# A change to a kernel

A Trainium2 kernel in raw Bass. Each change is traced through the code before it is run; then its result is given, and at the end why.

## The inputs

From the reference program:

~~~python
D_MODEL = 1024
BATCH = 1
SEQ = 256
DEPTH = 2
DEC_BATCH = 8
DEC_SEQ = 8
PAST_LEN = 2048
PAGE_SIZE = 128
HEAD_DIM = 64
N_HEADS = 8
N_KV_HEADS = 2
GROUP = N_HEADS // N_KV_HEADS
ATTN_DIM = N_HEADS * HEAD_DIM
KV_DIM = N_KV_HEADS * HEAD_DIM
WINDOW = 128
ATTN_SCALE = HEAD_DIM ** -0.5
CONV_DIM = 256
CONV_WIDTH = 3
N_MEM = 256
MEM_HEADS = 4
MEM_DIM = MEM_HEADS * HEAD_DIM
N_BRANCH = 3
IN_DIM = ATTN_DIM + 2 * KV_DIM + 3 * CONV_DIM + MEM_DIM + N_BRANCH * D_MODEL
D_FF = 2816
N_EXPERTS = 8
TOP_K = 2
N_DENSE = (DEPTH + 1) // 2
N_MOE = DEPTH // 2
ALPHA = (2 * DEPTH) ** 0.25
BETA = (8 * DEPTH) ** -0.25
LN_EPS = 1e-5
kernel_name = "hybrid_swa_sink_shortconv_memxattn_moe_deepnorm_step"
~~~

The reference program's inputs, by name, type and shape:

~~~text
x_prompt: float32 [1, 256, 1024]
x_sample: float32 [8, 8, 1024]
mem_prompt: float32 [1, 256, 1024]
cache_win_k: float32 [2, 8, 128, 2, 64]
cache_win_v: float32 [2, 8, 128, 2, 64]
cache_conv: float32 [2, 8, 2, 256]
cache_mem_k: float32 [2, 8, 256, 4, 64]
cache_mem_v: float32 [2, 8, 256, 4, 64]
w_in: float32 [2, 1024, 4864]
conv_w: float32 [2, 3, 256]
sink: float32 [2, 8]
p_attn: float32 [2, 512, 1024]
p_conv: float32 [2, 256, 1024]
p_mem: float32 [2, 256, 1024]
w_o: float32 [2, 1024, 1024]
w_mem_k: float32 [2, 1024, 256]
w_mem_v: float32 [2, 1024, 256]
ln1_g: float32 [2, 1024]
ln1_b: float32 [2, 1024]
ln2_g: float32 [2, 1024]
ln2_b: float32 [2, 1024]
ffn_w_gate: float32 [1, 1024, 2816]
ffn_w_up: float32 [1, 1024, 2816]
ffn_w_down: float32 [1, 2816, 1024]
router_w: float32 [1, 1024, 8]
router_b: float32 [1, 8]
exp_w_gate: float32 [1, 8, 1024, 2816]
exp_w_up: float32 [1, 8, 1024, 2816]
exp_w_down: float32 [1, 8, 2816, 1024]
~~~

## The kernel

This version passes the check below. Parts that the changes do not touch are left out, as marked.

~~~python
from contextlib import ExitStack
import concourse.bass as bass
from concourse import mybir
F32 = mybir.dt.float32
F32R = mybir.dt.float32r
BF16 = mybir.dt.bfloat16
I32 = mybir.dt.int32
U32 = mybir.dt.uint32
ALU = mybir.AluOpType
ACT = mybir.ActivationFunctionType
AX = mybir.AxisListType.X
P = 128
D = 1024
# ... lines 14 to 26 left out
NE = 8
ROUNDS = 3
PAIRS = NE // 2
UNIT = 2048
RING = 6
HI_RING = 3
HALVES = (slice(0, UNIT // 2), slice(UNIT // 2, UNIT))
RING_MOE = 11
# ... lines 35 to 37 left out
TILES = ((0, 128), (128, 128), (256, 64))
# ... lines 39 to 49 left out
STREAM = layer_units(0)[:1] + MEM_UNITS + layer_units(0)[1:] + ffn_units() + layer_units(1)
N_DENSE = len(STREAM)
UNIT_OF = {u: n for n, u in enumerate(STREAM)}
HIDDEN = [(512 * h, min(512, FF - 512 * h)) for h in range(6)]
# ... lines 54 to 56 left out
        at, width = HIDDEN[h]
# ... lines 58 to 61 left out
EXPERT = matrix_units("g", 0, 1) + matrix_units("u", 0, 1)
# ... lines 63 to 67 left out
NX = len(EXPERT)
NPAIR = 2 * NX
assert NPAIR % RING_MOE == 0 and NPAIR % HI_RING == 0
MOE_FIRST = RING_MOE - 3
LDX_STEP = 16 * NPAIR // RING_MOE
def halves_of(unit):
    return [h for h in range(6) if unit[1] <= HIDDEN[h][0] < unit[1] + unit[2]]
FIRST_UNIT = {(k, h): min(n for n, u in enumerate(EXPERT) if u[0] == k and h in halves_of(u)) for k in "gu" for h in range(6)}
LAST_UNIT = {(k, h): max(n for n, u in enumerate(EXPERT) if u[0] == k and h in halves_of(u)) for k in "gu" for h in range(6)}
HID_TILE = (0, 4, 0, 4, 8, 12)
SILU_AT = {2: 0, 6: 1, 12: 2, 18: 3, 24: 4, 27: 5}
# ... lines 79 to 91 stand in the diff
for _n, _u in enumerate(STREAM):
    if _n > 0:
        _at[_n % RING] += 32 if _u[0] == "pattn" else 16
    LD_VALUE.append(_at[_n % RING])
LD_BASE = list(_at)
JOBS = [("pmem", 0), ("pmem", 1), ("smem", 0), ("smem", 1),
        ("pwin", (0, 0)), ("pwin", (0, 1)), ("pwin", (1, 0)), ("pwin", (1, 1)), ("swin", 0)]
NJ = len(JOBS)
# ... lines 100 to 109 left out
    after = {0: [], 1: [("event", "memk", 0, 0)], 3: []}
# ... lines 111 to 120 left out
        after[w].sort(key=lambda x: 3 if x[0] == "event" and x[1] != "probs" else order[x[0]])
# ... lines 122 to 130 left out
    elif _u[0] in ("pconv", "pmem"):
# ... lines 132 to 146 left out
def build_trunk(nc, A, O):
    with ExitStack() as ctx:
        base = (nc.sbuf_base + 63) // 64 * 64
        end = nc.sbuf_usable_end
        place = {"at": base}
        def at(name, shape, dt, offset):
            words = 1
            for s in shape[1:]:
                words *= s
            assert offset + 4 * words <= end, (name, offset + 4 * words - end)
            return nc.alloc_sbuf_tensor_at(name, shape, dt, offset=offset)
# ... lines 158 to 164 left out
        def sem(name):
            return ctx.enter_context(nc.semaphore(name))
# ... lines 167 to 220 left out
        mem_kT_at = place["at"]
# ... lines 222 to 227 left out
        xstage = at("xstage", [P, 3, D], F32, mix_at)
        mstage = at("mstage", [P, 2, D], F32, mix_at + 12288)
# ... lines 230 to 232 left out
        vstage = at("vstage", [76, P], F32, mix_at + 40960)
        hTh = at("hTh", [P, 22, T], F32R, mix_at)
        hTl = at("hTl", [P, 22, T], F32R, mix_at + 4 * 22 * T)
# ... lines 236 to 241 stand in the diff
        xel = take("xel", [P, KD, 2 * P], F32R)
        acc = take("acc", [P, 3, D])
# ... lines 244 to 249 stand in the diff
        logit = take("logit", [P, 3, NE])
        top = take("top", [P, 3, 8])
        topi = take("topi", [P, 3, 8], U32)
        topf = take("topf", [P, 3, 8])
        pair = take("pair", [P, 3, 4])
        oh1 = take("oh1", [P, 3, NE])
        oh2 = take("oh2", [P, 3, NE])
        chosen = take("chosen", [P, 3, NE])
        posm = take("posm", [P, 3, NE])
# ... lines 259 to 262 left out
        total_i = take("total_i", [P, 1], I32)
        rb = take("rb", [NE, 1])
        moe_end = place["at"]
        place["at"] = small_at
        chosenb = take("chosenb", [P, 3, NE], BF16)
# ... lines 268 to 270 left out
        cnt = take("cnt", [P, 4])
        assert place["at"] <= small_at + 256
        ones = at("ones", [P, P], BF16, uout_at)
        rank_of = at("rank_of", [P, P], BF16, uout_at + 256)
# ... lines 275 to 280 stand in the diff
        yout = at("yout", [P, 3, D], F32, scratch_at)
        junk = at("junk", [P, 3, D], F32, scratch_at + 4 * 3 * D)
        ext_at = end - 4 * UNIT * (RING_MOE - RING)
        ext_at -= ext_at % 64
# ... lines 285 to 290 stand in the diff
                         for s in range(RING, RING_MOE)]
        ps = ctx.enter_context(nc.psum_tensor("ps", [P, 8, 512], F32))
        ps_sc = ps[:, 4:6, :].rearrange("p b (s w) -> p (b s) w", w=256)
        ps_tr = ps[:, 6:8, :]
        MEAN, VAR = 4, 5
        ld = [sem(f"loaded{s}") for s in range(RING_MOE)]
        hi_done = sem("hi_done")
        lo_done = sem("lo_done")
        unit_done = sem("unit_done")
# ... lines 300 to 329 left out
        pv_mm = sem("pv_mm")
        o_hi = sem("o_hi")
# ... lines 332 to 362 left out
        rt_total = sem("rt_total")
        xt_mm = sem("xt_mm")
        xt_hi = sem("xt_hi")
# ... lines 366 to 373 stand in the diff
        xe_hi = sem("xe_hi")
        xe_lo = sem("xe_lo")
        e_silu = sem("e_silu")
        e_h = sem("e_h")
        e_tr = sem("e_tr")
        e_hi = sem("e_hi")
# ... lines 380 to 385 stand in the diff
        gc_hi = sem("gc_hi")
        gcur_done = sem("gcur_done")
# ... lines 388 to 396 left out
        pchain = sem("pchain")
# ... lines 398 to 405 left out
        def wait_out(eng, l, tile):
            unit, last, mids = OUT_SIGNAL[tile]
            if last:
                eng.wait_ge(unit_done, UNIT_OF[layer_units(l)[unit]] + 1)
# ... lines 410 to 459 left out
        def _(sp):
            for t in range(2):
                sp.dma_start(xstage[:, t, :], A["x_prompt"][0, 128 * t:128 * t + 128, :]).then_inc(ld_x[t], 16)
            sp.dma_start(xstage[0:64, 2, :], A["x_sample"].rearrange("b t d -> (b t) d")).then_inc(ld_x[2], 16)
            for h in range(2):
                ks = slice(4 * h, 4 * h + 4)
                sp.dma_start(tiled(raw[0], 256)[:, ks], unit_source(STREAM[0])[:, ks]).then_inc(ld_first[h], 16)
            for n, u in enumerate(STREAM):
                if n == 0:
                    continue
                if n == 1:
                    for t in range(2):
                        sp.dma_start(mstage[:, t, :], A["mem_prompt"][0, 128 * t:128 * t + 128, :]).then_inc(ld_mem, 16)
                s = n % RING
                if n >= RING:
                    sp.wait_ge(unit_done, n - RING + 1)
                if u[0] == "pattn":
                    rows = A["p_attn"][u[1]].rearrange("(a g d) n -> a d g n", a=2, g=4)
                    for a in range(2):
                        sp.dma_start(tiled(raw[s], 512)[64 * a:64 * a + 64],
                                     rows[a, :, :, 512 * u[2]:512 * u[2] + 512]).then_inc(ld[s], 16)
                else:
                    src = unit_source(u)
                    sp.dma_start(tiled(raw[s], src.shape[2]), src).then_inc(ld[s], 16)
            def expert(e):
                return slice(e, e + 1) if isinstance(e, int) else bass.ds(e, 1)
            def expert_unit(e, m):
                unit = EXPERT[m % NX]
                s = (m + MOE_FIRST) % RING_MOE
                if unit[0] == "d":
                    i = unit[1]
                    src = A["exp_w_down"][0][expert(e), 256 * i:256 * i + 256, :]
                    sp.dma_start(tiled(raw_moe[s], D), src.rearrange("o (k p) n -> p (o k) n", p=P)).then_inc(ld[s], 16)
                    return
                kind, at, width, k, nk = unit
                src = A["exp_w_gate" if kind == "g" else "exp_w_up"][0][expert(e), P * k:P * (k + nk), at:at + width]
# ... lines 496 to 502 stand in the diff
            sp.wait_ge(tr_mm, 2 * N_EVENTS)
            for m in range(2):
# ... lines 505 to 510 stand in the diff
            with sp.Fori(0, loops) as before:
                pair_of_experts(before + 1, before)
            pair_of_experts(loops + 1, loops)
            pair_of_experts(loops + 2, loops + 1, final=True)
            sp.wait_ge(unit_done, loops * NPAIR + (N_DENSE + 3 * NPAIR - RING_MOE + 5))
            for buf, name in ((gain, "ln2_g"), (shift, "ln2_b")):
                sp.dma_start(buf[:, :], A[name][1:2, :].to_broadcast([P, D])).then_inc(ld_gb, 16)
            for t, (t0, tn) in enumerate(TILES):
                sp.wait_ge(fin_cp, t + 1)
                dst = (O["y_prompt"][0, t0:t0 + tn, :] if t < 2
                       else O["y_sample"].rearrange("b t d -> (b t) d"))
                sp.dma_start(dst, yout[0:tn, t, :]).then_inc(dma_y, 16)
            sp.wait_ge(dma_y, 16 * 3)
        @block.gpsimd
        def _(pool):
            steps = [0]
            def link(ins):
                steps[0] += 1
                ins.then_inc(pchain, 1)
                pool.wait_ge(pchain, steps[0])
# ... lines 531 to 533 left out
            pool.memset(mean_of[:, :], 1.0 / D).then_inc(const, 1)
# ... lines 535 to 573 left out
            for l in range(2):
                e0, j0 = l * N_EVENTS, l * NJ
                if l == 1:
                    pool.wait_ge(unit_done, UNIT_OF[("fd", 0, NBLK - 1)] + 1)
# ... lines 578 to 589 left out
                pool.wait_ge(pv_mm, j0 + 3)
# ... lines 591 to 603 left out
                if l == 0:
                    pool.wait_ge(tr_mm, e0 + EVENT_NO[("wink", 0, 0)] + 1)
                    load_mem_k(1, 0)
# ... lines 607 to 625 stand in the diff
        def _(act):
            def hi(n):
                if n >= N_DENSE:
                    hi_moe(0, n - N_DENSE)
                    return
                act.wait_ge(ld[n % RING], LD_VALUE[n])
                if n >= HI_RING:
                    act.wait_ge(unit_done, n - HI_RING + 1)
                act.activation(high[n % HI_RING][:, :], raw[n % RING][:, :], ACT.Copy).then_inc(hi_done, 1)
            def hi_moe(step, m):
                s = (m + MOE_FIRST) % RING_MOE
                act.wait_ge(ld[s], step * LDX_STEP + (LD_BASE[s] + 16 * (m // RING_MOE + 1)))
                act.wait_ge(unit_done, step * NPAIR + (N_DENSE + m - HI_RING + 1))
                act.activation(high[(N_DENSE + m) % HI_RING][:, :], raw_moe[s][:, :], ACT.Copy).then_inc(hi_done, 1)
            def start_part(k):
                act.wait_ge(start_tr, k + 1)
                bank, t, f = START[k]
                t0, tn = TILES[t]
                src = ps[:, bank, :].rearrange("p (f t) -> p f t", t=P)[:, :, 0:tn]
                act.activation((xh if k < X_STARTS else mTh)[:, f:f + 4, t0:t0 + tn], src, ACT.Copy).then_inc(start_hi, 1)
            for h, done in ((0, first_hi), (1, hi_done)):
# ... lines 647 to 649 left out
                act.activation(high[0][:, HALVES[h]], raw[0][:, HALVES[h]], ACT.Copy).then_inc(done, 1)
            hi(1)
            act.wait_ge(const, CONSTS)
            def memory():
                for k in range(X_STARTS, len(START)):
                    start_part(k)
                for n, u in enumerate(MEM_UNITS):
                    hi(UNIT_OF[u] + AHEAD)
                    if n in (1, 2):
                        l = n - 1
                        act.wait_ge(mkT_tr, l + 1)
                        act.activation(mkT[:, l, :, :], ps[:, 4 + l, :].rearrange("p (a m) -> p a m", m=256),
                                       ACT.Copy).then_inc(mkT_cp, 1)
            def event_copy(l, e):
                kind, g, r = e
                act.wait_ge(tr_mm, l * N_EVENTS + EVENT_NO[e] + 1)
                if kind == "memk":
                    act.activation(mem_kT[:, 2 * r:2 * r + 2, :, :],
                                   ps_tr[:, :, :].rearrange("p b (a m) -> p b a m", m=256), ACT.Copy).then_inc(tr_cp, 1)
                elif kind == "kvtok":
# ... lines 670 to 673 left out
                    act.activation(uext[:, :, NP + 2:].rearrange("p f (b t) -> p f b t", t=TS + 2)[:, :, :, 0:2],
                                   ps_tr[:, 0, 384:416].rearrange("p (f b r) -> p f b r", f=2, r=2),
                                   ACT.Copy).then_inc(tr_cp, 1)
# ... lines 677 to 761 left out
            def mixer(l):
                units = layer_units(l)
                for i, u in enumerate(units):
                    n = UNIT_OF[u]
                    hi(n + AHEAD)
                    if u[0] == "z":
                        z_copy(l, 2 * u[2])
                        z_copy(l, 2 * u[2] + 1)
                        if u[2] == 7:
                            act.wait_ge(conv_done, l + 1)
                            act.activation(och[:, :, :], hbc[:, 4:6, :], ACT.Copy).then_inc(och_done, 1)
# ... lines 773 to 781 left out
                    if u[0] == "pattn":
                        for f in range(4 * u[2], 4 * u[2] + 4):
                            act.wait_ge(merge_done, l * len(MERGES) + MERGE_NO[("pattn", f)] + 1)
                            act.activation(xh[:, f, :], merged[:, f, :], ACT.Copy, scale=0.5).then_inc(mh_done, 1)
            mixer(0)
            layer_norm(0, True, 0)
            for i in range(NBLK):
                for half in range(2):
                    hi(UNIT_OF[("fg" if half == 0 else "fu", 0, i)] + AHEAD)
                    if half == 0 and i >= 1:
                        act.wait_ge(ff_h, i)
                        act.activation(hTh[:, 2 * i - 2:2 * i, :], hfull[:, (i - 1) % 2, :, :], ACT.Copy).then_inc(ff_hi, 1)
                    if half == 1:
                        act.wait_ge(unit_done, UNIT_OF[("fg", 0, i)] + 1)
                        if i >= 2:
                            act.wait_ge(ff_h, i - 1)
                        act.activation(silu[:, i % 2, :, :], ps[:, 4 * (i % 2):4 * (i % 2) + 2, 0:T], ACT.Silu).then_inc(ff_silu, 1)
            act.wait_ge(ff_h, NBLK)
# ... lines 800 to 805 stand in the diff
            def xtok_hi(k):
                t, half = k % 3, slice(512 * (k // 3), 512 * (k // 3) + 512)
                act.wait_ge(xt_mm, k + 1)
                if t < 2:
                    act.activation(xtokh[:, t, half], ps[:, XT_BANK[k], :], ACT.Copy).then_inc(xt_hi, 1)
                else:
                    act.activation(xsam[:, half], ps[:, XT_BANK[k], :], ACT.Copy).then_inc(xt_hi, 1)
            def gathered(first, c, bank=7):
                act.wait_ge(gath_mm, first + (c + 1))
                act.activation(xeh[:, 2 * c:2 * c + 2, :], ps[:, bank, :].rearrange("p (f s) -> p f s", s=2 * P),
                               ACT.Copy).then_inc(xe_hi, 1)
            def hidden_hi(at, h):
                tiles = HIDDEN[h][1] // P
                act.wait_ge(e_tr, at + (h + 1))
                act.activation(heh[:, HID_TILE[h]:HID_TILE[h] + tiles, :],
                               ps[:, 6, 0:P * tiles].rearrange("p (f s) -> p f s", s=P), ACT.Copy).then_inc(e_hi, 1)
            act.wait_ge(rt_mm, 1)
            act.wait_ge(ld_const, CONST_LOADS + 32)
            act.activation(logitT[:, :], ps[0:NE, 0, 0:T], ACT.Identity, bias=rb[:, 0:1]).then_inc(rt_bias, 1)
# ... lines 825 to 827 left out
            act.activation(pair[:, :, 1:2], pair[:, :, 0:1], ACT.Exp).then_inc(rt_exp, 1)
            def residual(k):
                half = slice(512 * (k // 3), 512 * (k // 3) + 512)
                act.wait_ge(xt_lo, k + 1)
                act.activation(acc[:, k % 3, half], ps[:, XT_BANK[k], :], ACT.Copy, scale=ALPHA).then_inc(acc_cp, 1)
# ... lines 833 to 839 left out
            act.activation(row_f[:, 2:3], eps[:, 0:1], ACT.Copy).then_inc(e_silu, 1)
            def pair_of_experts(step, before=0, first=False, final=False):
                act.activation(row_f[:, 3:4], eps[:, 0:1], ACT.Silu)
                for m in range(NPAIR):
                    j, n = divmod(m, NX)
                    if not final or m + AHEAD < NPAIR:
# ... lines 846 to 849 left out
                                       ACT.Silu).then_inc(e_silu, 1)
                    if n - 1 in TURN_AFTER:
# ... lines 852 to 860 stand in the diff
            act.wait_ge(rt_total, 1)
            loops = act.value_load(total_i[0:1, 0:1], min_val=PAIRS - 3, max_val=ROUNDS * PAIRS - 3)
            with act.Fori(0, loops) as before:
                pair_of_experts(before + 1, before)
            pair_of_experts(loops + 1, loops)
            pair_of_experts(loops + 2, loops + 1, final=True)
            act.activation(row_f[:, 2:3], eps[:, 0:1], ACT.Sqrt)
            def total_of(t):
                act.wait_ge(acc_done, 2 * t + 2)
                act.activation(yout[:, t, :], acc[:, t, :], ACT.Copy, accum_out=stat[:, t, 0:1]).then_inc(sum_done, 1)
            def deviation(t):
# ... lines 872 to 875 left out
                act.activation(stat[:, t, 3:4], stat[:, t, 2:3], ACT.Sqrt, scale=1.0 / D, bias=eps[:, 0:1]).then_inc(sdev_done, 1)
# ... lines 877 to 883 left out
        def _(dve):
            links = [0]
            def link(ins):
                links[0] += 1
                ins.then_inc(chain, 1)
                dve.wait_ge(chain, links[0])
            def lo_moe(step, m):
                s = (m + MOE_FIRST) % RING_MOE
                dve.wait_ge(hi_done, step * NPAIR + (N_DENSE + m + 1))
                dve.tensor_tensor(low_moe[s][:, :], raw_moe[s][:, :],
                                  high[(N_DENSE + m) % HI_RING][:, :].bitcast(F32), ALU.subtract).then_inc(lo_done, 1)
            def lo(n):
# ... lines 896 to 899 left out
                dve.tensor_tensor(low[n % RING][:, :], raw[n % RING][:, :],
                                  high[n % HI_RING][:, :].bitcast(F32), ALU.subtract).then_inc(lo_done, 1)
            def start_part(k):
                bank, t, f = START[k]
                t0, tn = TILES[t]
# ... lines 905 to 907 left out
                dve.tensor_tensor(low_part[:, f:f + 4, t0:t0 + tn], src,
                                  high_part[:, f:f + 4, t0:t0 + tn].bitcast(F32), ALU.subtract).then_inc(start_lo, 1)
# ... lines 910 to 916 left out
            def masks():
# ... lines 918 to 922 left out
                for bg in range(2):
                    first, last_key = row_f[:, 2:3], row_f[:, 3:4]
# ... lines 925 to 1118 left out
            for k, f in enumerate((4, 5, 6, 7, 0, 1, 2, 3)):
                if k < KD - 1:
                    dve.wait_ge(down_mm, k + 1)
                else:
                    dve.wait_ge(unit_done, UNIT_OF[("fd", 0, NBLK - 1)] + 1)
                dve.scalar_tensor_tensor(x[:, f, :], x[:, f, :], ALPHA, ps[:, f, 0:T], ALU.mult, ALU.add).then_inc(resid, 1)
# ... lines 1125 to 1130 left out
            def xtok_lo(k):
                t, half = k % 3, slice(512 * (k // 3), 512 * (k // 3) + 512)
                dve.wait_ge(xt_hi, k + 1)
                if t < 2:
                    dve.tensor_tensor(xtokl[:, t, half], ps[:, XT_BANK[k], :], xtokh[:, t, half].bitcast(F32),
                                      ALU.subtract).then_inc(xt_lo, 1)
                else:
                    dve.tensor_tensor(xsam[64:128, half], ps[64:128, XT_BANK[k], :], xsam[64:128, half].bitcast(F32),
                                      ALU.subtract).then_inc(xt_lo, 1)
# ... lines 1140 to 1144 left out
            dve.tensor_tensor(pair[:, :, 0:1], top[:, :, 1:2], top[:, :, 0:1], ALU.subtract).then_inc(rt_diff, 1)
# ... lines 1146 to 1149 left out
            experts = iota_f[:, 0:NE].unsqueeze(1).to_broadcast([P, 3, NE])
            wide = lambda a: a.to_broadcast([P, 3, NE])
# ... lines 1152 to 1154 left out
            dve.tensor_copy(chosenb[:, :, :], chosen[:, :, :]).then_inc(rt_sel, 1)
# ... lines 1156 to 1159 left out
            for k in range(ROUNDS):
                last = dve.tensor_scalar(pos[:, :, NE * k:NE * k + NE], posm[:, :, :], 65536.0 - 128.0 * k, None, ALU.add)
            link(last)
            def one_hot(step):
                dve.tensor_copy(pcur[:, :, :], pos[:, :, bass.ds(step * 2, 2)]).then_inc(pc_done, 1)
                dve.wait_ge(pc_done, step + 1)
                slots = iota_f[:, :].unsqueeze(1).unsqueeze(1).to_broadcast([P, 3, 2, P])
                dve.tensor_tensor(onehot[:, :, :, :], slots, pcur[:, :, :].unsqueeze(3).to_broadcast([P, 3, 2, P]),
# ... lines 1168 to 1176 stand in the diff
                dve.wait_ge(xe_hi, first + (c + 1))
                dve.tensor_tensor(xel[:, 2 * c:2 * c + 2, :], ps[:, bank, :].rearrange("p (f s) -> p f s", s=2 * P),
                                  xeh[:, 2 * c:2 * c + 2, :].bitcast(F32), ALU.subtract).then_inc(xe_lo, 1)
# ... lines 1180 to 1182 left out
            link(dve.tensor_reduce(cnt[:, 0:1], ps[:, 1, 56:64], AX, ALU.max))
            link(dve.tensor_scalar(cnt[:, 1:2], cnt[:, 0:1], 128.0, float(PAIRS), ALU.is_gt, ALU.mult))
# ... lines 1185 to 1187 left out
            dve.tensor_copy(total_i[:, :], cnt[:, 3:4]).then_inc(rt_total, 1)
# ... lines 1189 to 1193 left out
            link(dve.tensor_scalar(pair[:, :, 2:3], pair[:, :, 1:2], 1.0, None, ALU.add))
            link(dve.reciprocal(pair[:, :, 2:3], pair[:, :, 2:3]))
            link(dve.tensor_tensor(pair[:, :, 3:4], pair[:, :, 1:2], pair[:, :, 2:3], ALU.mult))
            dve.tensor_tensor(oh1[:, :, :], oh1[:, :, :], wide(pair[:, :, 2:3]), ALU.mult)
            link(dve.tensor_tensor(oh2[:, :, :], oh2[:, :, :], wide(pair[:, :, 3:4]), ALU.mult))
# ... lines 1199 to 1216 stand in the diff
                    j, n = divmod(m, NX)
                    at = step * 12 + 6 * j
                    for h in MULT_AT.get(n, ()):
                        width = HIDDEN[h][1]
                        dve.wait_ge(e_silu, at + (h + 2))
# ... lines 1222 to 1235 stand in the diff
                        lo_moe(step, m + AHEAD)
                    if n - 1 in TURN_AFTER:
# ... lines 1238 to 1248 stand in the diff
            dve.wait_ge(rt_total, 1)
            loops = dve.value_load(total_i[0:1, 0:1], min_val=PAIRS - 3, max_val=ROUNDS * PAIRS - 3)
            with dve.Fori(0, loops) as before:
                pair_of_experts(before + 1, before)
            pair_of_experts(loops + 1, loops)
            pair_of_experts(loops + 2, loops + 1, final=True)
            def last_add(g):
                half = slice(512 * (g % 2), 512 * (g % 2) + 512)
                dve.wait_ge(fin_mm, g + 1)
                dve.tensor_tensor(acc[:, g // 2, half], acc[:, g // 2, half], ps[:, 2 + g, :], ALU.add).then_inc(acc_done, 1)
            def minus_mean(t):
                dve.wait_ge(sum_done, t + 1)
                dve.tensor_scalar(stat[:, t, 1:2], stat[:, t, 0:1], -1.0 / D, None, ALU.mult).then_inc(mean_done, 1)
# ... lines 1262 to 1286 left out
        def _(pe):
# ... lines 1288 to 1294 left out
            def start_part(k):
                bank, t, f0 = START[k]
                tn = TILES[t][1]
# ... lines 1298 to 1583 left out
            def token_major(k):
                t0, tn = TILES[k % 3]
# ... lines 1586 to 1616 left out
            def slots_of(j):
                for t, (t0, tn) in enumerate(TILES):
                    last = pe.transpose(ps[:, SLOT_BANK[j], t0:t0 + tn], onehot[0:tn, t, j, :].bitcast(F32), ident[0:tn, 0:tn])
                last.then_inc(slot_mm, 1)
            def gates_of():
# ... lines 1622 to 1625 left out
                last.then_inc(slot_mm, 1)
            def scatter(out, g, j, first, last):
                half = slice(512 * (g % 2), 512 * (g % 2) + 512)
                tokens = slot[:, j, P * (g // 2):P * (g // 2) + P]
                pe.matmul(out, tokens, ygh[:, j, half], start=first, stop=False)
                return pe.matmul(out, tokens, ygl[:, j, half], start=False, stop=last)
# ... lines 1632 to 1638 left out
            def pair_of_experts(step, before=0, first=False, final=False):
                for m in range(NPAIR):
                    j, n = divmod(m, NX)
                    at = step * 12 + 6 * j
                    unit = EXPERT[n]
                    pe.wait_ge(lo_done, step * NPAIR + (N_DENSE + m + 1))
                    wh, wl = high[(N_DENSE + m) % HI_RING], low_moe[(m + MOE_FIRST) % RING_MOE]
                    if unit[0] == "d":
                        i = unit[1]
# ... lines 1648 to 1654 stand in the diff
                                c = slice(D * k + 512 * half, D * k + 512 * half + 512)
                                out = ps[:, half, :]
                                pe.matmul(out, heh[:, tile, :], wh[:, c], start=i == 0 and k == 0, stop=False)
                                pe.matmul(out, heh[:, tile, :], wl[:, c], start=False, stop=False)
                                last = pe.matmul(out, hel[:, tile, :], wh[:, c], start=False, stop=i == NBLK - 1 and k == 1)
                    else:
# ... lines 1661 to 1664 left out
                        for k in range(k0, k0 + nk):
                            if j == 0 and n < 4 and k % 2 == 0:
                                pe.wait_ge(xe_lo, step * 4 + (k // 2 + 1))
                            for h in halves_of(unit):
                                wide = HIDDEN[h][1]
                                c = slice(width * (k - k0) + HIDDEN[h][0] - col, width * (k - k0) + HIDDEN[h][0] - col + wide)
                                out = ps[:, (2 if kind == "g" else 4) + h % 2, 0:wide]
                                slots = slice(P * j, P * j + P)
                                pe.matmul(out, xeh[:, k, slots], wh[:, c], start=k == 0, stop=False)
                                pe.matmul(out, xeh[:, k, slots], wl[:, c], start=False, stop=False)
                                last = pe.matmul(out, xel[:, k, slots], wh[:, c], start=False, stop=k == KD - 1)
                    last.then_inc(unit_done, 1)
                    if n in TURN_AFTER:
# ... lines 1678 to 1712 stand in the diff
                        elif c == 2:
                            pe.wait_ge(e_h, at + 6)
                        else:
                            pe.wait_ge(xe_lo, step * 4 + 5)
                        gather(c, GATHER_BANK[c])
            pair_of_experts(0, first=True)
            pe.wait_ge(rt_total, 1)
            loops = pe.value_load(total_i[0:1, 0:1], min_val=PAIRS - 3, max_val=ROUNDS * PAIRS - 3)
            with pe.Fori(0, loops) as before:
                pair_of_experts(before + 1, before)
            pair_of_experts(loops + 1, loops)
# ... lines 1724 to 1733 stand in the diff
        "cache_mem_v", "w_in", "conv_w", "sink", "p_attn", "p_conv", "p_mem", "w_o", "w_mem_k", "w_mem_v",
        "ln1_g", "ln1_b", "ln2_g", "ln2_b", "ffn_w_gate", "ffn_w_up", "ffn_w_down", "router_w", "router_b",
        "exp_w_gate", "exp_w_up", "exp_w_down"]
# ... lines 1737 to 1742 left out
def kernel(**inputs):
# ... lines 1744 to 1749 left out
    for name in _INS:
        a = _np.ascontiguousarray(inputs[name])
        arrays[f"in_{name}_dram"] = a
        A[name] = nc.dram_tensor(f"in_{name}_dram", a.shape, _mybir.dt.from_np(a.dtype), kind="ExternalInput").ap()
# ... lines 1754 to 1758 left out
~~~

## The check

Each version is built for the chip and then run in the instruction-level simulator with its race detector on. The run must end, and the outputs must be finite and agree with the reference within bounds. A version can fail by a data race, a semaphore race, a deadlock, NaN or inf, wrong values, a read of memory that it has not written, or a refusal by the build. The simulator fills memory that was never written with NaN and refuses most reads of bytes that still belong to an earlier tile.

## Change 1, to the kernel above

~~~diff
--- before.py
+++ after.py
@@ -79,13 +79,12 @@
 MULT_AT = {4: (0,), 8: (1,), 14: (2,), 20: (3,), 26: (4,), 28: (5,)}
 TURN_AFTER = {5: 0, 9: 1, 15: 2, 21: 3, 27: 4, 29: 5}
 GATHER_AFTER = {28: 0, 29: 1, 30: 2, 31: 3}
-SCATTER_AFTER = {n: n for n in range(6)}
 SLOTS_AFTER = {6: 0, 7: 1}
 GATES_AFTER = 8
-SCATTER_BANK = (7, 0, 1, 7, 0, 1)
 SLOT_BANK = (7, 6)
 GATHER_BANK = (7, 3, 4, 7)
 ONE_HOT_AT = 14
+ROW_AT = {26 + 4 * i: i for i in range(6)}
 for (_k, _h), _n in LAST_UNIT.items():
     assert all(n > _n for n, hs in (SILU_AT.items() if _k == "g" else [(n, x) for n, xs in MULT_AT.items() for x in xs]) if hs == _h)
 LD_VALUE, _at = [], [0] * RING_MOE
@@ -236,6 +235,7 @@
         silu = at("silu", [P, 2, 2, T], F32, mix_at + 8 * 22 * T)
         hfull = at("hfull", [P, 2, 2, T], F32, mix_at + 8 * 22 * T + 16 * T)
         place["at"] = scratch_at
+        rows_at = place["at"]
         xtokh = take("xtokh", [P, 2, D], F32R)
         xtokl = take("xtokl", [P, 2, D], F32R)
         xsam = take("xsam", [P, D], F32R)
@@ -244,6 +244,7 @@
         heh = take("heh", [P, 14, P], F32R)
         hel = take("hel", [P, 14, P], F32R)
         sil = take("sil", [P, 2, 512])
+        ygh_at = place["at"]
         ygh = take("ygh", [P, 2, D], F32R)
         ygl = take("ygl", [P, 2, D], F32R)
         slot = take("slot", [P, 2, 3 * P], F32R)
@@ -275,6 +276,12 @@
         rank_sam = at("rank_sam", [64, P], BF16, uout_at + 512)
         rw = at("rw", [P, KD, NE], F32, uout_at + 768)
         place["at"] = moe_end
+        yraw = [nc.alloc_sbuf_tensor_at(f"yraw{j}", [P, D], F32, offset=ygh_at + 4 * D * j) for j in range(2)]
+        place_tmp, place_row, share = top[:, :, 0:2], top[:, :, 2:4], top[:, :, 4:6]
+        place_idx, rank_e, limit = topi[:, :, 0:2], chosen, cnt[:, 0:1]
+        row_at = [rows_at + 4 * D * i for i in range(5)] + [rows_at]
+        rows = [nc.alloc_sbuf_tensor_at(f"rows{i}", [P, D], F32, offset=o) for i, o in enumerate(row_at)]
+        ybuf = nc.dram_tensor("ybuf", (ROUNDS * NE * P, D), F32).ap()
         xeh = at("xeh", [P, KD, 2 * P], F32R, x_at)
         onehot = at("onehot", [P, 3, 2, P], F32R, mean_of_at)
         logitT = at("logitT", [NE, T], F32, std_at)
@@ -285,6 +292,7 @@
         assert place["at"] <= ext_at, place["at"] - ext_at
         raw_moe = raw + [at(f"raw{s}", [P, UNIT], F32, ext_at + 4 * UNIT * (s - RING))
                          for s in range(RING, RING_MOE)]
+        zeros = at("zeros", [P, UNIT], F32, mem_kT_at)
         gain = at("gain", [P, D], F32, ring_at + 4 * UNIT)
         shift = at("shift", [P, D], F32, ring_at + 4 * UNIT + 4 * D)
         low_moe = low + [at(f"low{s}", [P, UNIT], F32R, ext_at + 4 * UNIT * (s - RING))
@@ -366,8 +374,6 @@
         xt_lo = sem("xt_lo")
         acc_cp = sem("acc_cp")
         oh_done = sem("oh_done")
-        scat_mm = sem("scat_mm")
-        scat_cp = sem("scat_cp")
         slot_mm = sem("slot_mm")
         slot_cp = sem("slot_cp")
         gath_mm = sem("gath_mm")
@@ -380,6 +386,12 @@
         e_lo = sem("e_lo")
         y_hi = sem("y_hi")
         y_lo = sem("y_lo")
+        y_out = sem("y_out")
+        y_stored = sem("y_stored")
+        y_blank = sem("y_blank")
+        placed = sem("placed")
+        row_ld = [sem(f"row_ld{i}") for i in range(6)]
+        row_used = sem("row_used")
         fin_mm = sem("fin_mm")
         fin_g = sem("fin_g")
         gc_done = sem("gc_done")
@@ -496,7 +508,15 @@
                 sp.dma_start(tiled(raw_moe[s], width), src.rearrange("o (k p) n -> p (o k) n", p=P)).then_inc(ld[s], 16)
             def pair_of_experts(step, before=0, first=False, final=False):
                 experts = [(step * 2 + i) % NE for i in range(3)]
+                def store(j, rows_of):
+                    sp.dma_start(ybuf[rows_of, :], yraw[j][:, :]).then_inc(y_stored, 16)
                 for m in range(2, NPAIR if final else NPAIR + 2):
+                    if m == NX + RING_MOE + 2 and not final:
+                        sp.wait_ge(y_out, step * 2 + 2)
+                        store(0, slice(0, P) if first else bass.ds(before * 256 + 256, P))
+                    if m == RING_MOE + 2 and not first:
+                        sp.wait_ge(y_out, before * 2 + 3)
+                        store(1, bass.ds(before * 256 + P, P))
                     sp.wait_ge(unit_done, step * NPAIR + (N_DENSE - RING_MOE + m + 1))
                     expert_unit(experts[m // NX], m)
             sp.wait_ge(pv_mm, 2 * NJ)
@@ -505,6 +525,7 @@
                 expert_unit(0, m)
             sp.wait_ge(unit_done, N_DENSE)
             sp.wait_ge(dma_mid, 16 * (8 + 20 * 2))
+            sp.wait_ge(y_blank, 16 * ROUNDS * NE // 2)
             pair_of_experts(0, first=True)
             sp.wait_ge(rt_total, 1)
             loops = sp.value_load(total_i[0:1, 0:1], min_val=PAIRS - 3, max_val=ROUNDS * PAIRS - 3)
@@ -607,19 +628,39 @@
                     pool.wait_ge(pv_mm, j0 + 4)
                     load_mem_v(1, 0)
                 pool.wait_ge(dma_mid, 16 * (8 + 20 * (l + 1)))
+                if l == 0:
+                    pool.wait_ge(pv_mm, NJ)
+                    link(pool.memset(zeros[:, :], 0.0))
+                    for i in range(ROUNDS * NE // 2):
+                        pool.dma_start(ybuf[2 * P * i:2 * P * i + 2 * P, :].rearrange("(p r) n -> p (r n)", p=P),
+                                       zeros[:, :]).then_inc(y_blank, 16)
             pool.wait_ge(unit_done, N_DENSE)
             pool.dma_start(rw[:, :, :], A["router_w"][0].rearrange("(k p) e -> p k e", p=P)).then_inc(ld_const, 16)
             pool.dma_start(rb[:, :], A["router_b"][0:1, :].rearrange("o e -> e o")).then_inc(ld_const, 16)
             link(pool.memset(ones[:, :], 1.0))
             link(pool.memset(slot[:, :, :].bitcast(F32), 0.0))
             link(pool.memset(ygh[:, :, :].bitcast(F32), 0.0))
-            pool.memset(ygl[:, :, :].bitcast(F32), 0.0).then_inc(y_lo, 1)
+            pool.memset(ygl[:, :, :].bitcast(F32), 0.0).then_inc(y_out, 1)
             pool.affine_select(out=rank_of[:, :], in_=ones[:, :], compare_op=ALU.is_gt, fill=0.0,
                                base=0, pattern=[[1, P]], channel_multiplier=-1).then_inc(const, 1)
             pool.affine_select(out=rank_sam[:, :], in_=ones[0:64, :], compare_op=ALU.is_gt, fill=0.0,
                                base=0, pattern=[[0, 2], [1, 64]], channel_multiplier=-1).then_inc(const, 1)
             pool.wait_ge(dma_mid, 16 * (8 + 20 * 2))
             pool.wait_ge(dma_out, 16 * 4)
+            pool.wait_ge(rt_total, 1)
+            loops = pool.value_load(total_i[0:1, 0:1], min_val=PAIRS - 3, max_val=ROUNDS * PAIRS - 3)
+            pool.wait_ge(y_stored, loops * 32 + 64)
+            link(pool.tensor_tensor(rb[:, :], rb[:, :], rb[:, :], ALU.subtract))
+            pool.wait_ge(xe_lo, loops * 4 + 12)
+            link(pool.tensor_tensor(rb[:, :], rb[:, :], rb[:, :], ALU.subtract))
+            pool.wait_ge(placed, 1)
+            for i in range(6):
+                t, tn = i // 2, TILES[i // 2][1]
+                if i == 5:
+                    pool.wait_ge(row_used, 1)
+                pool.indirect_dma_start(rows[i][0:tn, :], None, ybuf[:, :],
+                                        bass.IndirectOffsetOnAxis(ap=place_idx[0:tn, t, i % 2:i % 2 + 1], axis=0)
+                                        ).then_inc(row_ld[i], 16)
         CONSTS = 7
         CONST_LOADS = 18 * 16
         @block.scalar
@@ -800,6 +841,7 @@
             act.activation(hTh[:, 2 * NBLK - 2:2 * NBLK, :], hfull[:, (NBLK - 1) % 2, :, :], ACT.Copy).then_inc(ff_hi, 1)
             for i in range(NBLK):
                 hi(UNIT_OF[("fd", 0, i)] + AHEAD)
+            act.wait_ge(y_blank, 16 * ROUNDS * NE // 2)
             layer_norm(1, True, 32)
             mixer(1)
             layer_norm(2, False, 8)
@@ -852,9 +894,15 @@
                         hidden_hi(step * 12 + 6 * j, TURN_AFTER[n - 1])
                     if j == 1 and not final and n - 1 in GATHER_AFTER:
                         gathered(step * 4 + 4, GATHER_AFTER[n - 1], GATHER_BANK[GATHER_AFTER[n - 1]])
-                    if n == NX - 1:
+                    if n == NX - 1 and not final:
                         act.wait_ge(unit_done, step * NPAIR + (N_DENSE + m + 1))
-                        act.wait_ge(slot_cp, step * 3 + 3)
+                        if not first:
+                            act.wait_ge(y_stored, before * 32 + 16 * (j + 1))
+                        act.activation(yraw[j][:, :], ps[:, 0:2, :].rearrange("p b n -> p (b n)"), ACT.Copy).then_inc(y_out, 1)
+                    if n == NX - 1 and final:
+                        act.wait_ge(unit_done, step * NPAIR + (N_DENSE + m + 1))
+                        act.wait_ge(y_stored, before * 32 + 16 * (j + 1))
+                        act.wait_ge(slot_cp, 3)
                         act.activation(ygh[:, j, :], ps[:, 0:2, :].rearrange("p b n -> p (b n)"), ACT.Copy,
                                        scale=gs[:, j:j + 1]).then_inc(y_hi, 1)
             pair_of_experts(0, first=True)
@@ -1168,9 +1216,9 @@
                                   ALU.is_equal).then_inc(oh_done, 1)
             def gate_columns(step):
                 dve.tensor_copy(gcur[:, :, :], gates[:, :, bass.ds(step * 2, 2)]).then_inc(gcur_done, 1)
-                dve.wait_ge(gcur_done, step + 1)
+                dve.wait_ge(gcur_done, 1)
                 dve.tensor_copy(gsplit[:, :, :, 0], gcur[:, :, :]).then_inc(gc_hi, 1)
-                dve.wait_ge(gc_hi, step + 1)
+                dve.wait_ge(gc_hi, 1)
                 dve.tensor_tensor(gsplit[:, :, :, 1], gcur[:, :, :], gsplit[:, :, :, 0].bitcast(F32),
                                   ALU.subtract).then_inc(gc_done, 1)
             def tokens_lo(first, c, bank=7):
@@ -1199,18 +1247,38 @@
             for k in range(ROUNDS):
                 last = dve.tensor_tensor(gates[:, :, NE * k:NE * k + NE], oh1[:, :, :], oh2[:, :, :], ALU.add)
             link(last)
-            gate_columns(0)
+            def places():
+                e1 = [oh1, oh2]
+                for i in range(2):
+                    dve.tensor_copy(place_tmp[:, :, i:i + 1], topf[:, :, i:i + 1])
+                    dve.tensor_copy(share[:, :, i:i + 1], pair[:, :, 2 + i:3 + i])
+                    link(dve.tensor_tensor(rank_e[:, :, :], experts, wide(topf[:, :, i:i + 1]), ALU.is_equal))
+                    link(dve.scalar_tensor_tensor(rank_e[:, :, :], posm[:, :, :], 65536.0, rank_e[:, :, :], ALU.add, ALU.mult))
+                    link(dve.tensor_reduce(place_row[:, :, i], rank_e[:, :, :], AX, ALU.add))
+                link(dve.scalar_tensor_tensor(place_tmp[:, :, :], place_tmp[:, :, :], 128.0, place_row[:, :, :], ALU.mult, ALU.add))
+                for k in range(1, ROUNDS):
+                    link(dve.tensor_scalar(rank_e[:, :, 0:2], place_row[:, :, :], 128.0 * k, 128.0 * (NE - 1), ALU.is_ge, ALU.mult))
+                    link(dve.tensor_tensor(place_tmp[:, :, :], place_tmp[:, :, :], rank_e[:, :, 0:2], ALU.add))
+                link(dve.tensor_scalar(limit, cnt[:, 3:4], 256.0, 512.0, ALU.mult, ALU.add))
+                link(dve.tensor_scalar(place_row[:, :, :], place_tmp[:, :, :], limit, None, ALU.is_lt))
+                link(dve.tensor_tensor(share[:, :, :], share[:, :, :], place_row[:, :, :], ALU.mult))
+                link(dve.tensor_tensor(place_tmp[:, :, :], place_tmp[:, :, :], place_row[:, :, :], ALU.mult))
+                dve.tensor_copy(place_idx[:, :, :], place_tmp[:, :, :]).then_inc(placed, 1)
+            places()
+            def add_row(i):
+                t = i // 2
+                tn = TILES[t][1]
+                dve.wait_ge(row_ld[i], 16)
+                link(dve.scalar_tensor_tensor(acc[0:tn, t, :], rows[i][0:tn, :], share[0:tn, t, i % 2:i % 2 + 1], acc[0:tn, t, :],
+                                              ALU.mult, ALU.add))
+                if i == 0:
+                    dve.tensor_copy(rank_e[:, 0, 0:1], share[:, 0, 0:1]).then_inc(row_used, 1)
             def hidden_lo(at, h):
                 tiles = HIDDEN[h][1] // P
                 to = slice(HID_TILE[h], HID_TILE[h] + tiles)
                 dve.wait_ge(e_hi, at + (h + 1))
                 dve.tensor_tensor(hel[:, to, :], ps[:, 6, 0:P * tiles].rearrange("p (f s) -> p f s", s=P),
                                   heh[:, to, :].bitcast(F32), ALU.subtract).then_inc(e_lo, 1)
-            def add_back(count, g):
-                half = slice(512 * (g % 2), 512 * (g % 2) + 512)
-                dve.wait_ge(scat_mm, count + (g + 1))
-                dve.tensor_tensor(acc[:, g // 2, half], acc[:, g // 2, half], ps[:, SCATTER_BANK[g], :],
-                                  ALU.add).then_inc(scat_cp, 1)
             dve.wait_ge(acc_cp, 6)
             def pair_of_experts(step, before=0, first=False, final=False):
                 for m in range(NPAIR):
@@ -1222,14 +1290,12 @@
                         dve.wait_ge(unit_done, step * NPAIR + (N_DENSE + NX * j + LAST_UNIT["u", h] + 1))
                         dve.tensor_tensor(sil[:, h % 2, 0:width], sil[:, h % 2, 0:width], ps[:, 4 + h % 2, 0:width],
                                           ALU.mult).then_inc(e_h, 1)
-                    if j == 0 and not first and n - 1 in SCATTER_AFTER:
-                        add_back(before * 6, SCATTER_AFTER[n - 1])
-                    if j == 0 and n - 1 in SLOTS_AFTER:
+                    if j == 0 and final and n - 1 in SLOTS_AFTER:
                         i = SLOTS_AFTER[n - 1]
-                        dve.wait_ge(slot_mm, step * 3 + (i + 1))
+                        dve.wait_ge(slot_mm, i + 1)
                         dve.tensor_copy(slot[:, i, 0:T], ps[:, SLOT_BANK[i], 0:T]).then_inc(slot_cp, 1)
-                    if j == 0 and n - 1 == GATES_AFTER:
-                        dve.wait_ge(slot_mm, step * 3 + 3)
+                    if j == 0 and final and n - 1 == GATES_AFTER:
+                        dve.wait_ge(slot_mm, 3)
                         dve.tensor_reduce(gs[:, :], ps[:, 7, 0:4].rearrange("p (j c) -> p j c", c=2), AX, ALU.add
                                           ).then_inc(slot_cp, 1)
                     if not final or m + AHEAD < NPAIR:
@@ -1238,11 +1304,14 @@
                         hidden_lo(at, TURN_AFTER[n - 1])
                     if j == 1 and not final and n == ONE_HOT_AT:
                         one_hot(step + 1)
-                        gate_columns(step + 1)
+                    if j == 0 and final and n == 1:
+                        gate_columns(step)
+                    if final and m in ROW_AT:
+                        add_row(ROW_AT[m])
                     if j == 1 and not final and n - 1 in GATHER_AFTER:
                         tokens_lo(step * 4 + 4, GATHER_AFTER[n - 1], GATHER_BANK[GATHER_AFTER[n - 1]])
-                    if n == NX - 1:
-                        dve.wait_ge(y_hi, step * 2 + (j + 1))
+                    if n == NX - 1 and final:
+                        dve.wait_ge(y_hi, j + 1)
                         dve.scalar_tensor_tensor(ygl[:, j, :], ps[:, 0:2, :].rearrange("p b n -> p (b n)"), gs[:, j:j + 1],
                                                  ygh[:, j, :].bitcast(F32), ALU.mult, ALU.subtract).then_inc(y_lo, 1)
             pair_of_experts(0, first=True)
@@ -1648,7 +1717,10 @@
                         h = i // 2
                         pe.wait_ge(e_lo, at + (h + 2))
                         if i == 0:
-                            pe.wait_ge(y_lo, step * 2 + (j + 1))
+                            if final and j == 1:
+                                pe.wait_ge(y_lo, 1)
+                            else:
+                                pe.wait_ge(y_out, step * 2 + (j + 1))
                         for k in range(2):
                             tile = HID_TILE[h] + 2 * (i % 2) + k
                             for half in range(2):
@@ -1678,35 +1750,22 @@
                         h = TURN_AFTER[n]
                         pe.wait_ge(e_h, at + (h + 2))
                         pe.wait_ge(e_lo, at + (h + 1))
-                        if j == 0 and h == 1:
-                            pe.wait_ge(slot_cp, step * 3 + 2)
+                        if j == 0 and h == 1 and final:
+                            pe.wait_ge(slot_cp, 2)
                         for f in range(HIDDEN[h][1] // P):
                             last = pe.transpose(ps[:, 6, P * f:P * f + P], sil[:, h % 2, P * f:P * f + P], ident[:, :])
                         last.then_inc(e_tr, 1)
-                    if j == 0 and not first and n in SCATTER_AFTER:
-                        g = SCATTER_AFTER[n]
-                        if g == 0:
-                            pe.wait_ge(y_lo, step * 2 + 1)
-                            pe.wait_ge(xe_lo, step * 4 + 4)
-                        elif g >= 3:
-                            pe.wait_ge(scat_cp, before * 6 + (g - 2))
-                        scatter(ps[:, SCATTER_BANK[g], :], g, 0, True, False)
-                        scatter(ps[:, SCATTER_BANK[g], :], g, 1, False, True).then_inc(scat_mm, 1)
-                    if j == 0 and n in SLOTS_AFTER:
-                        if SLOTS_AFTER[n] == 0:
-                            if not first:
-                                pe.wait_ge(scat_cp, before * 6 + 6)
-                        else:
+                    if j == 0 and final and n in SLOTS_AFTER:
+                        if SLOTS_AFTER[n] == 1:
                             pe.wait_ge(e_lo, at + 2)
                         slots_of(SLOTS_AFTER[n])
-                    if j == 0 and n == GATES_AFTER:
-                        pe.wait_ge(slot_cp, step * 3 + 1)
-                        pe.wait_ge(gc_done, step + 1)
+                    if j == 0 and final and n == GATES_AFTER:
+                        pe.wait_ge(slot_cp, 1)
+                        pe.wait_ge(gc_done, 1)
                         gates_of()
                     if j == 1 and not final and n in GATHER_AFTER:
                         c = GATHER_AFTER[n]
                         if c == 0:
-                            pe.wait_ge(slot_cp, step * 3 + 3)
                             pe.wait_ge(oh_done, step + 2)
                         elif c == 1:
                             pe.wait_ge(e_silu, at + 7)
@@ -1724,10 +1783,10 @@
             pair_of_experts(loops + 2, loops + 1, final=True)
             pe.wait_ge(e_h, loops * 12 + 37)
             pe.wait_ge(e_lo, loops * 12 + 37)
-            pe.wait_ge(y_lo, loops * 2 + 6)
+            pe.wait_ge(y_lo, 1)
             for g in range(6):
                 scatter(ps[:, 2 + g, :], g, 0, True, False)
-            pe.wait_ge(y_lo, loops * 2 + 7)
+            pe.wait_ge(y_lo, 2)
             for g in range(6):
                 scatter(ps[:, 2 + g, :], g, 1, False, True).then_inc(fin_mm, 1)
 _INS = ["x_prompt", "x_sample", "mem_prompt", "cache_win_k", "cache_win_v", "cache_conv", "cache_mem_k",
~~~

### Trace

1. The hunks, in order.
   - Tables: the scatter tables go; `ROW_AT` = {26:0, 30:1, ..., 46:5} comes in.
   - Addresses: `rows_at` is the start of `xtokh`; `yraw[0..1]` lie on `ygh`; `rows[0..5]` lie on `xtokh`/`xtokl`/`xsam`, with row 5 on row 0. `place_*`, `share`, `rank_e` and `limit` are views of `top`, `topi`, `chosen` and `cnt`. `ybuf` is DRAM; `zeros` is on `mem_kT`.
   - Semaphores: `scat_*` out; `y_out`, `y_stored`, `y_blank`, `placed`, `row_ld[6]`, `row_used` in.
   - SP: two stores per pair and a wait on `y_blank`.
   - Pool: zero fill of `ybuf`, memset now signals `y_out`, six indirect reads.
   - ACT: PSUM banks 0-1 go to `yraw`, except in the final pair, which fills `ygh`.
   - DVE: `places`, `add_row`; gates and slots only in the final pair.
   - PE: in-loop scatters removed, waits renumbered.

2. Sizes. `rows` takes 5 x 4096 = 20480 bytes. `xtokh` 8192 + `xtokl` 8192 + `xsam` 4096 = 20480, so it fits exactly. `yraw` takes 8192, as `ygh` does. `mem_kT` is filled as 4 x 2 x 256 words = 8192 bytes, equal to `zeros`.

3. Zero fill. Can it hit live keys? Pool waits `pv_mm, NJ`, which follows the layer 0 attention reads. ACT waits for all 12 `y_blank` completions before `layer_norm(1...)` and `mixer(1)`, where `mem_kT` is written again. Each DMA covers 256 rows of 1024 and [128, 2048] of `zeros`. 12 x 256 = 3072 = `ROUNDS * NE * P`. SP also waits for the full count before storing. Closed.

4. `y_out` counts. The memset gives 1 and each non-final pair gives 2.
   - Pair 0: PE needs 1 for j=0 and 2 for j=1. Pair 1 needs 3 and 4.
   - Final pair, step = loops+2: PE needs 2·loops+5 for j=0; the total is 1+2(loops+2) = 2·loops+5. For j=1 it waits `y_lo, 1`, the DVE read of banks 0-1.
   - ACT's first `yraw` write follows `unit_done` of a unit for which PE had waited on the memset. Closed.

5. Removed scatter waits. Does `slots_of(0)` overwrite bank 7 too early? Its last reader is gather chunk 3. The kept `xe_lo, step * 4 + (k // 2 + 1)` reaches step*4+4 at k=6, within n<4, before n=6. `slots_of(1)` uses bank 6 after `e_lo, at + 2`. `gates_of` waits `slot_cp, 1`. The one-hot of the next pair is written after DVE finished `tokens_lo` of the current one, so its last reader is done. Closed.

6. Placement arithmetic. Round k, expert e, rank r in 128k..128k+127 lives at (8k+e)·128 + r − 128k = 128e + r + 896k. The code adds `128.0 * (NE - 1)` = 896 once per threshold passed, which agrees. `limit` is 256·`cnt[3]`+512, and `cnt[3]` is what becomes `total_i`, so it equals the (loops+2)·256 stored rows. Rows above the limit get index 0 and share 0; the final pair adds them by scatter. Values stay exact in fp32. Each dependent result has a `link` before its read.

7. Stores. Name them S0 (pair 0, j=0), S1 (pair 0, j=1), S2 (pair 1, j=0), and so on. In pair 1, `before`=0: S1 goes to row 128 and S2 to row 256. Pair 0 issues one, pairs 1..loops+1 two each, the final pair one: 2·loops+4 stores, 32·loops+64 increments, which is Pool's wait. Closed for the total.

8. Row reads. Pool also waits `xe_lo, loops * 4 + 12`, all 4(loops+3) gathered chunks, so `xtokh`, `xtokl` and `xsam` are dead. Each `rows[i]` has its own semaphore. Row 5 waits `row_used`, raised after the linked `add_row(0)`. The last store is issued near PE unit 2 of the final pair, while DVE first waits at m=26, so no cycle forms. `yout` is written only after `acc_done`, later on DVE than every `add_row`. Closed.

9. Partial waits on `y_stored`. Does `act.wait_ge(y_stored, before * 32 + 16 * (j + 1))` mean that the store of `yraw[j]` has landed? Pair 1, j=0: the wait is 16 and is meant for S0.
   - S0 is issued in pair 0 at SP index 33+11+2 = 46, after `y_out` 2.
   - S1 is issued in pair 1 at SP index 13, after `y_out` 3. By then SP has passed `unit_done` only for about two units of pair 1.
   - ACT reaches this wait at n=32 of pair 1, well after S1 may have gone out.
   - ACT's pair 0 copies skip the wait (`if not first`), and SP never waits on `y_stored`. No printed line orders completion of S0 before issue of S1.

10. Could the queue order supply this? Both stores and the expert loads go out from SP. The Trainium skill's DMA page says completion is not FIFO per issuing engine, and that with two DMAs in flight on one semaphore the later one's early engine completions can fill the count. PE's use of later weight loads proves those loads, not S0. So 15 increments of S0 and one of S1 can meet 16, and ACT may then overwrite `yraw[0]` while S0 still reads it.

11. A middle trip. Pair 1, j=1 waits 32 for S1, at m=65. S2 is issued at SP index 46 after `y_out` 4. ACT's copy for j=0 had waited only for 16. S2 may therefore be in flight with S1, and 32 can be met by S0, part of S1 and part of S2. The pattern repeats each pair. The last wait, 32·loops+64, is a full total and safe; the final j=0 wait of 32·loops+48 is partial again.

12. Contrast within the kernel. `ld_x[t]`, `ld_first[h]` and `row_ld[i]` give transfers that overlap their own semaphores. From unit to unit, `ld[s]` is reused only after `unit_done` proves the previous load consumed. `y_blank` is waited only at its total. `y_stored` is shared by overlapping stores and waited at intermediate values.

13. Weighing. Counts, addresses, placement and PSUM reuse close. The shared `y_stored` does not: its intermediate waits can be met by increments of different stores. In simulated time S0 very likely lands long before S1, so values would be right, and only the race detector would object. If it takes one queue's DMAs as completing in order, the version passes, which keeps the forecast uncertain. The forecast is a semaphore race at ACT's first wait on `y_stored`, with the `yraw` overwrite as its consequence.

Verdict before the run: it fails with a semaphore race (chance of passing: 45 in 100).

### Result

The version passed the check. It also gave the right result on a Trainium2 chip.

## Why change 1 passed

A near version failed with a data race:

~~~text
RaceCondition: Single-core race (core 0)
WRITE(zeros_174) without proper synchronization with prior op READ(omh_99) which is DVE instruction #101, but this WRITE is only synchronized with DVE instructions through #96.
Prior Instruction I-4997 : DVE TensorTensor wait:S[o_hi]>=4 out=[dt.float32r@oml_100_set+288:[[640, 64], [1, 32]]] in=[dt.float32@ps_set+1536:[[4096, 64], [32, 4], [1, 8]], dt.float32@omh_99_set+288:[[640, 64], [1, 32]]] op=AluOpType.subtract 
Current Instruction I-2046 :  PL Memset wait:S[dma_mid]>=448 out=[dt.float32@zeros_174_set:[[2048, 128], [1, 2048]]] mode=Const constant=0  update:S[pchain]++1
~~~

From that version to this one:

~~~diff
--- before.py
+++ after.py
@@ -293,5 +293,5 @@
         raw_moe = raw + [at(f"raw{s}", [P, UNIT], F32, ext_at + 4 * UNIT * (s - RING))
                          for s in range(RING, RING_MOE)]
-        zeros = at("zeros", [P, UNIT], F32, ext_at)
+        zeros = at("zeros", [P, UNIT], F32, mem_kT_at)
         gain = at("gain", [P, D], F32, ring_at + 4 * UNIT)
         shift = at("shift", [P, D], F32, ring_at + 4 * UNIT + 4 * D)
@@ -630,4 +630,5 @@
                 pool.wait_ge(dma_mid, 16 * (8 + 20 * (l + 1)))
                 if l == 0:
+                    pool.wait_ge(pv_mm, NJ)
                     link(pool.memset(zeros[:, :], 0.0))
                     for i in range(ROUNDS * NE // 2):
@@ -841,4 +842,5 @@
             for i in range(NBLK):
                 hi(UNIT_OF[("fd", 0, i)] + AHEAD)
+            act.wait_ge(y_blank, 16 * ROUNDS * NE // 2)
             layer_norm(1, True, 32)
             mixer(1)
~~~

The easiest place to break is the blank buffer `zeros`, laid over memory that other engines still use. In the near version it lay at `ext_at`, and Pool's last wait before the memset was for `dma_mid` 448 = 16 × (8 + 20). DVE's TensorTensor that waits `o_hi` 4 still read `omh` there, and the message finds the memset ordered only behind DVE #96, not #101.

This version puts it at `mem_kT_at` and adds `pool.wait_ge(pv_mm, NJ)`, so all nine layer 0 attention jobs come first, and with them those whose scores use the keys in `mem_kT`. The move removes the overlap with `omh`. `act.wait_ge(y_blank, 16 * ROUNDS * NE // 2)`, 192, holds ACT's layer 1 key copies until all twelve fills have read the zeros.

The shared `y_stored` is safe too. With NX = 33 and NPAIR = 66, S0 is issued before load 46 of pair 0. S1 is issued at index 13 of pair 1, after two units of pair 1 are done, so load 46 has completed. S2 follows after 35 units of pair 1, so load 13 has completed. The rule is the Trainium skill's DMA page: a completion increment lands only after every earlier write from that SDMA engine. These 128-partition transfers use all 16 engines.

The trace in hindsight. The forecast was wrong. Step 9 said "No printed line orders completion of S0 before issue of S1", and step 10 said later weight loads prove "those loads, not S0". The DMA page was read for "not FIFO per issuing engine"; its strongly ordered increment across queues was left out. That warning's counterexample is a later k = 1 DMA after a k = 16 one, while here both use 16 engines. Together with SP's `unit_done` wait before each load, this puts each store's completion before the next store's issue.

Step 11 is false for the same reason: S1 has landed before S2 goes out, and the partial final wait of 32·loops + 48 names a store already landed. Step 12's contrast shows no fault, since the stores do not overlap; the passing version has no such race. Step 3 examined the buffer that broke in the near version and closed its new place, `mem_kT_at`, with the right waits.

To carry over. When DMA stores share one semaphore with intermediate waits, check whether a later full-width load on the same queue, already waited on before the next store is issued, proves the earlier store landed on the same engines. When scratch is laid over live memory, order its first write after the last reader and the next owner's write after its last use.
